# A change to a kernel

A Trainium2 kernel in Tile. Each change is traced through the code before it is run; then its result is given, and at the end why.

## The inputs

From the reference program:

~~~python
D_MODEL = 1024
BATCH = 1
SEQ = 1024
DEPTH = 1
N_META = 16
HEAD_DIM = 64
MIX_WIDTH = D_MODEL
W_A = MIX_WIDTH // 2
W_B = MIX_WIDTH - W_A
N_HEADS_A = W_A // HEAD_DIM
N_HEADS_B = W_B // HEAD_DIM
CONV_A_WIDTH = 3
CONV_B_WIDTH = 31
IN_PROJ_WIDTH = 3 * W_A + 2 * W_B
D_FF = ((8 * D_MODEL // 3 + 255) // 256) * 256
RMS_EPS = 1e-6
LN_EPS = 1e-5
kernel_name = "hybrid_shortconv_conformer_block"
_drawn_inputs = setup_inputs
def setup_inputs(seed: int = 0) -> dict:
    key = jax.random.key(seed)
    ks = jax.random.split(key, 20)
    f32 = jnp.float32
    def nrm(k, shape, scale):
        return jax.random.normal(k, shape, f32) * scale
    def gain(k, n):
        return jnp.ones((DEPTH, n), f32) + 0.05 * jax.random.normal(k, (DEPTH, n), f32)
    return {
        "x": jax.random.normal(ks[0], (BATCH, SEQ, D_MODEL), f32),
        "meta_tokens": nrm(ks[1], (N_META, D_MODEL), 1.0),
        "pre_mix_norm": gain(ks[2], D_MODEL),
        "w_in": nrm(ks[3], (DEPTH, D_MODEL, IN_PROJ_WIDTH), D_MODEL ** -0.5),
        "conv_a_w": nrm(ks[4], (DEPTH, CONV_A_WIDTH, W_A), CONV_A_WIDTH ** -0.5),
        "conv_b_w": nrm(ks[5], (DEPTH, CONV_B_WIDTH, W_B), CONV_B_WIDTH ** -0.5),
        "conv_b_bias": nrm(ks[6], (DEPTH, W_B), 0.02),
        "ln_b_gain": gain(ks[7], W_B),
        "ln_b_bias": nrm(ks[8], (DEPTH, W_B), 0.02),
        "w_out": nrm(ks[9], (DEPTH, MIX_WIDTH, D_MODEL), MIX_WIDTH ** -0.5),
        "post_mix_norm": gain(ks[10], D_MODEL),
        "pre_ffn_norm": gain(ks[11], D_MODEL),
        "w_gate": nrm(ks[12], (DEPTH, D_MODEL, D_FF), D_MODEL ** -0.5),
        "w_up": nrm(ks[13], (DEPTH, D_MODEL, D_FF), D_MODEL ** -0.5),
        "w_down": nrm(ks[14], (DEPTH, D_FF, D_MODEL), D_FF ** -0.5),
        "post_ffn_norm": gain(ks[15], D_MODEL),
    }
def setup_inputs(seed=0):
    import zlib
    import numpy as np
    out = dict(_drawn_inputs(seed))
    spreads = {}
    factors = {'conv_b_bias': 3.372, 'ln_b_bias': 6.503}
    for name, (base, spread) in spreads.items():
        noise = np.random.default_rng([zlib.crc32(name.encode()), seed]).standard_normal(out[name].shape)
        drawn = base * np.exp(spread * noise) if base else spread * noise
        out[name] = __import__('jax').numpy.asarray(drawn.astype(out[name].dtype))
    for name, factor in factors.items():
        out[name] = (out[name] * factor).astype(out[name].dtype)
    return out
~~~

## The kernel

This version passes the check below. Parts that the changes do not touch are left out, as marked.

~~~python
from contextlib import ExitStack
import concourse.bass as bass
import concourse.tile as tile
from concourse import mybir
from concourse.masks import make_identity
from concourse._compat import with_exitstack
F32 = mybir.dt.float32
F32R = mybir.dt.float32r
AF = mybir.ActivationFunctionType
ALU = mybir.AluOpType
PSUM = bass.MemoryType.PSUM
P = 128
D = 1024
SEQ = 1024
META = 16
PAD = 4
TT = PAD + META + SEQ
T3 = TT // 3
CA = 3
CB = 31
TC = SEQ + CA - 1
C3 = TC // 3
G0 = CB - 1 - META - PAD
DFF = 2816
KD = D // P
NF = DFF // P
NP = NF // 2
HALF = SEQ // 2
RMS_EPS = 1e-6
LN_EPS = 1e-5
RSCALE = -0.5
HEAD = (1, 8, 8, 8)
O_CA = 0
O_CB = O_CA + 4 * CA
O_CBB = O_CB + 4 * CB
O_LG = O_CBB + 4
O_LB = O_LG + 4
NPAR = O_LB + 4
LINE = 16
FILL = 104
NE = CB // 2 + 1
def lines(n):
    return -(-n // LINE) * LINE
@with_exitstack
def hybrid_block(ctx: ExitStack, tc: tile.TileContext, xT, x, w_first, w_in, w_out, w_gate, w_up, w_down, par, g_post, g_ffn, g_out, out):
    nc = tc.nc
    const = ctx.enter_context(tc.tile_pool(name="const", bufs=1))
    dram = ctx.enter_context(tc.tile_pool(name="dram", bufs=1, space=bass.MemoryType.DRAM))
    edge = ctx.enter_context(tc.tile_pool(name="edge", bufs=1, side="right"))
    edge.tile([P, 120], F32, name="edge")
    wp = ctx.enter_context(tc.tile_pool(name="wp", bufs=3))
    sm = ctx.enter_context(tc.tile_pool(name="sm", bufs=2))
    tp = ctx.enter_context(tc.tile_pool(name="tp", bufs=5))
    fill = ctx.enter_context(tc.tile_pool(name="fill", bufs=1))
    fill.tile([P, FILL], F32, name="fill")
    bp = ctx.enter_context(tc.tile_pool(name="bp", bufs=2))
    xs_ = ExitStack()
    xa = xs_.enter_context(tc.tile_pool(name="xa", bufs=8))
    p1 = ExitStack()
    gp = p1.enter_context(tc.tile_pool(name="gp", bufs=4))
    ct = p1.enter_context(tc.tile_pool(name="ct", bufs=2))
    fs = ExitStack()
    fp = fs.enter_context(tc.tile_pool(name="fp", bufs=1, side="right"))
    pa = ExitStack()
    aux = pa.enter_context(tc.tile_pool(name="aux", bufs=2, space=PSUM))
    px = ExitStack()
    ps1 = px.enter_context(tc.tile_pool(name="ps1", bufs=2, space=PSUM))
    order_ = ExitStack()
    order_.enter_context(tc.manual_schedule())
    ident = const.tile([P, P], F32, name="ident")
    ones = const.tile([P, P], F32R, name="ones")
    of = ones.bitcast(F32)
    nc.vector.memset(of, 1.0 / 512.0)
    pw = aux.tile([P, 512], F32, tag="a", name="warm")
    for n in (P,) * 7 + (P // 2,):
        nc.tensor.matmul(pw[:, :n], of, of[:, :n], start=True, stop=True)
    par_ = const.tile([P, lines(NPAR)], F32, name="pr")
    pr = par_[:, :NPAR]
    wsum = const.tile([P, 4, NE], F32, name="wsum")
    def big(name, dt=F32R, pool=None):
        return (pool or xg).tile([P, 4 * HALF], dt, tag="x", name=name)
    def row(pool, tag, name, n, dt=F32, **k):
        return pool.tile([P, n], dt, tag=tag, name=name, **k)
    def blocks(t):
        return t[:, : 4 * HALF].rearrange("p (a b) -> p a b", a=4)
    def mm3(o, lh, ll, rh, rl, start, stop, again=False):
        nc.tensor.matmul(o, lh, rh, start=start, stop=False, skip_group_check=again)
        nc.tensor.matmul(o, lh, rl, start=False, stop=False, skip_group_check=again)
        nc.tensor.matmul(o, ll, rh, start=False, stop=stop, skip_group_check=again)
# ... lines 90 to 92 left out
    def table(f):
        nc.scalar.activation(eps[:, 2:3], eps[:, 0:1], f)
    def rsqrt_n(ss, inv_n, e, n, name):
        v, s, t, r = (sm.tile([P, 16], F32, tag=c, name=f"{c}_{name}")[:, :n] for c in ("v", "s", "tt", "r"))
        at = eps[:, 0:1] if e == RMS_EPS else eps[:, 1:2]
        nc.scalar.activation(s, ss, AF.Abs_reciprocal_sqrt, scale=inv_n, bias=at)
        nc.vector.tensor_scalar(v, ss, inv_n, e, op0=ALU.mult, op1=ALU.add)
        nc.vector.tensor_tensor(t, s, s, op=ALU.mult)
        nc.vector.tensor_tensor(t, t, v, op=ALU.mult)
        nc.vector.scalar_tensor_tensor(r, t, 3.0, s, op0=ALU.subtract, op1=ALU.mult)
        return r
    xhb = [xa.tile([P, 2 * TT], F32R, tag="x", name=f"xh{j}").rearrange("p (a b) -> p a b", a=2) for j in range(4)]
    xlb = [xa.tile([P, 2 * TT], F32R, tag="x", name=f"xl{j}").rearrange("p (a b) -> p a b", a=2) for j in range(4)]
    xh = [xhb[k // 2][:, k % 2, :] for k in range(KD)]
    xl = [xlb[k // 2][:, k % 2, :] for k in range(KD)]
    UNITS = [(c, a) for a in range(1, 4) for c in "gv"] + [(c, a) for a in range(4) for c in "chb"]
    BASE = {"b": 0, "c": 4, "h": 8, "v": 12, "g": 16}
    raw_w, split_w = {}, {}
    def load_unit(u, cuts=(slice(0, D),)):
        ws = raw_w[u] = wp.tile([P, D], F32, tag="ws", name=f"ws_{u[0]}{u[1]}")
        for c in cuts:
            nc.sync.dma_start(ws[:, c], w_in[BASE[u[0]] + u[1]][:, c])
    def split_unit(u, eng=None):
        wh, wl = (wp.tile([P, D], F32R, tag=t, name=f"{t}_{u[0]}{u[1]}") for t in ("wh", "wl"))
        nc.scalar.copy(wh, raw_w[u])
        (eng or nc.gpsimd).tensor_tensor(wl, raw_w[u], wh.bitcast(F32), op=ALU.subtract)
        split_w[u] = [t.rearrange("p (k c) -> p k c", k=KD) for t in (wh, wl)]
    wu = {}
    def load_o(k):
        raw_w["o", k] = wp.tile([P, D], F32, tag="ws", name=f"ws_o{k}")
        nc.sync.dma_start(raw_w["o", k], w_out[k])
    def split_o(k, eng=None):
        if k in (3, 4):
            wu[k] = [held[k - 3][:, q, :] for q in range(2)]
        else:
            wu[k] = [wp.tile([P, D], F32R, tag=t, name=f"{t}_o{k}") for t in ("wh", "wl")]
        nc.scalar.copy(wu[k][0], raw_w["o", k])
        (eng or nc.vector).tensor_tensor(wu[k][1], raw_w["o", k], wu[k][0].bitcast(F32), op=ALU.subtract)
    def third(j):
        return slice(max(j * T3 - PAD, 0), (j + 1) * T3 - PAD)
    def load_x(k, cuts=(slice(None),)):
        t = row(gp, "g", f"xs{k}", G0 + TT)[:, G0 + PAD :] if k in (5, 6) else row(tp, "t", f"xs{k}", TT)[:, PAD:]
        for c in cuts:
            nc.sync.dma_start(t[:, c], xT[k][:, c])
        return t
    sa = [row(gp, "g", f"sa{j}", G0 + TT)[:, G0 + PAD :] for j in range(2)]
    def round_x(k, c=slice(None)):
        nc.scalar.activation(xh[k][:, PAD:][:, c], xs[k][:, c], AF.Copy, scale=mix[:, k : k + 1])
    def rest_x(k, c=slice(None)):
        nc.vector.scalar_tensor_tensor(xl[k][:, PAD:][:, c], xs[k][:, c], mix[:, k : k + 1], xh[k][:, PAD:][:, c].bitcast(F32), op0=ALU.mult, op1=ALU.subtract)
    def square_x(k):
        nc.scalar.activation(sa[k] if k < 2 else xs[k], xs[k], AF.Square)
    def add_x(k):
        nc.vector.tensor_tensor(sa[k % 2], sa[k % 2], xs[k], op=ALU.add)
    xs = {}
    FIRST = [("g", 0), ("v", 0), ("g", 1)]
    NU = len(FIRST) * P
    CUTS = [(0, 1), (1, 2), (2, 3), (3, 5), (5, 8)]
    raw_f = [bp.tile([P, 2 * SEQ], F32, tag="x", name=f"wf{i}") for i in range(2)]
    mix = raw_f[0][:, :KD]
    fh, fl = (fp.tile([P, KD * NU], F32R, tag=t, name=t) for t in ("fh", "fl"))
    for i, u in enumerate(FIRST):
        split_w[u] = [t.rearrange("p (k c) -> p k c", k=KD)[:, :, i * P : (i + 1) * P] for t in (fh, fl)]
    def first_raw(i):
        k0, k1 = CUTS[i]
        o = KD + k0 * NU if k0 < 5 else 0
        return raw_f[k0 // 5][:, o : o + (k1 - k0) * NU]
    def load_first(i, eng=None):
        k0, k1 = CUTS[i]
        if i:
            (eng or nc.sync).dma_start(first_raw(i), w_first[:, KD + k0 * NU : KD + k1 * NU])
        else:
            (eng or nc.sync).dma_start(raw_f[0][:, : KD + NU], w_first[:, : KD + NU])
    def split_first(i, lo=True, hi=True, eng=None):
        c = slice(CUTS[i][0] * NU, CUTS[i][1] * NU)
        if hi:
            (eng or nc.scalar.copy)(fh[:, c], first_raw(i))
        if lo:
            nc.vector.tensor_tensor(fl[:, c], first_raw(i), fh[:, c].bitcast(F32), op=ALU.subtract)
# ... lines 172 to 220 left out
    nc.vector.tensor_tensor(sa[0], sa[0], sa[1], op=ALU.add)
    def mm_k(p, w, k, t0, n, parts):
        for j in range(parts) if isinstance(parts, int) else parts:
            ts_ = slice(t0 + j * n, t0 + (j + 1) * n)
            mm3(p[:, j, :n], w[0][:, k], w[1][:, k], xh[k][:, ts_], xl[k][:, ts_], k == 0, k == KD - 1)
    pu = {(c, 0): ps1.tile([P, 3, 512], F32, tag="p", name=f"p_{c}0") for c in "gv"}
    pg1 = aux.tile([P, 512], F32, tag="a", name="p_g1a")
    def mm_first(u, k, parts=(0, 1, 2)):
        p = pg1.rearrange("p (a b) -> p a b", a=1) if u == FIRST[2] else pu[u]
        mm_k(p, split_w[u], k, 0, T3, (0,) if u == FIRST[2] else parts)
# ... lines 231 to 243 left out
    def three(t):
        return t.rearrange("p (a b) -> p a b", a=3)
# ... lines 246 to 256 left out
    def root_x():
        ss = pu["v", 1] = ps1.tile([P, 3, 512], F32, tag="p", name="p_v1")
# ... lines 259 to 274 left out
    def gate(a):
        sg[a] = row(tp, "t", f"sg{a}", TT)
        if a == 1:
            nc.vector.tensor_tensor(sg[a][:, :T3], pg1[:, :T3], rB[:, :T3], op=ALU.mult)
        j = a == 1
        nc.vector.tensor_tensor(three(sg[a])[:, j:], pu["g", a][:, j:, :T3], rB3[:, j:], op=ALU.mult)
        nc.scalar.activation(sg[a], sg[a], AF.Sigmoid)
        nc.gpsimd.tensor_tensor(sg[a], sg[a], rB, op=ALU.mult)
    def new_g(a):
        eo = row(gp, "g", f"g{a}", G0 + TT).rearrange("p (r n) -> p r n", r=2)
        nc.gpsimd.memset(eo[:, :, : G0 // 2], 0.0)
        gpad[a] = eo[:, 0], eo[:, 1]
        return eo[:, :, G0 // 2 :]
    def value(a):
        o3 = new_g(a)
        n = T3 // 2
        for i in range(3):
            nc.vector.tensor_tensor(o3[:, :, i * n : (i + 1) * n], pu["v", a][:, i, :T3].rearrange("p (n r) -> p r n", r=2), three(sg[a])[:, i].rearrange("p (n r) -> p r n", r=2), op=ALU.mult)
    zt = [bp.tile([P, 2, SEQ], F32, tag="x", name=f"z{a}") for a in range(2)]
# ... lines 294 to 296 left out
    def halves_of(a):
        return z[a][:, :HALF], z[a][:, HALF:]
    def conv_head(a, between=None):
        if HEAD[a] > 1:
            ze, zo = halves_of(a)
            o = gpad[a][1]
            nc.scalar.activation(zo, o[:, :HALF], AF.Identity, scale=wc(a, 0), bias=pr[:, O_CBB + a : O_CBB + a + 1])
            for i in range(1, HEAD[a]):
                t = ct.tile([P, HALF], F32, tag="ct", name=f"ct{a}{i}")
                nc.scalar.activation(t, o[:, i : i + HALF], AF.Copy, scale=wc(a, i))
                nc.gpsimd.tensor_tensor(zo, zo, t, op=ALU.add)
                if between and i == 4:
                    between()
    dd = {}
    def differences(a):
        e, o = gpad[a]
        dd[a] = ct.tile([P, (G0 + TT) // 2], F32, tag="d", name=f"d{a}")
        nc.gpsimd.tensor_tensor(dd[a], e, o, op=ALU.subtract)
        nc.gpsimd.tensor_tensor(e[:, 1:], e[:, 1:], o[:, :-1], op=ALU.subtract)
    def taps(src, w, first, n, init, acc, out):
        for i in range(first, n):
            nc.vector.scalar_tensor_tensor(out if i == n - 1 else acc, src[:, i : i + HALF], w(i), init if i == first else acc, op0=ALU.mult, op1=ALU.add)
            yield
    def by_turns(*gens):
        gens = list(gens)
        while gens:
            for g in gens[:]:
                if next(g, None) is None and g.gi_frame is None:
                    gens.remove(g)
                else:
                    yield
    def conv(a):
        e, o = gpad[a]
        ze, zo = halves_of(a)
        both = aux.tile([P, 512], F32, tag="a", name=f"ac{a}")
        if HEAD[a] > 1:
            nc.scalar.copy(both, zo)
        else:
            nc.scalar.activation(both, o[:, :HALF], AF.Identity, scale=wc(a, 0), bias=pr[:, O_CBB + a : O_CBB + a + 1])
        yield from taps(o, lambda i: wc(a, i), HEAD[a], NE, both, both, both)
        ae = aux.tile([P, 512], F32, tag="a", name=f"ae{a}")
        yield from by_turns(taps(dd[a], lambda i: wb(a, 2 * i), 0, NE, both, ae, ze), taps(e[:, 1:], lambda i: wb(a, 2 * i + 1), 0, NE - 1, both, both, zo))
    def all_taps():
        for a in range(4):
            yield from conv(a)
    conv_taps = all_taps()
    def tap(n):
        for i in range(n):
            next(conv_taps, None)
# ... lines 346 to 352 left out
    def after_c(a):
        cs[a] = row(tp, "t", f"cs{a}", TT)[:, :TC]
        nc.scalar.copy(three(cs[a]), pu["c", a][:, :, :C3])
        side_of(a).tensor_tensor(cs[a], cs[a], rC, op=ALU.mult)
    def after_h(a):
        nc.vector.tensor_tensor(three(cs[a]), pu["h", a][:, :, :C3], three(cs[a]), op=ALU.mult)
        cv[a] = row(tp, "t", f"cv{a}", TT)[:, :SEQ]
        nc.scalar.activation(cv[a], cs[a][:, 0:SEQ], AF.Copy, scale=wa(a, 0))
        for j in range(1, CA):
            u = row(tp, "t", f"u{a}{j}", TT)[:, :SEQ]
            nc.scalar.activation(u, cs[a][:, j : j + SEQ], AF.Copy, scale=wa(a, j))
            side_of(a).tensor_tensor(cv[a], cv[a], u, op=ALU.add)
        side_of(a).tensor_tensor(cv[a], cv[a], rS, op=ALU.mult)
    def after_b(a):
        y = big(f"y{a}", pool=rp)
        yh[a], yl[a] = y[:, :SEQ], y[:, SEQ:]
        for q in range(2):
            s = slice(q * HALF, (q + 1) * HALF)
            nc.vector.tensor_tensor(cv[a][:, s], pu["b", a][:, q, :], cv[a][:, s], op=ALU.mult)
        nc.scalar.copy(yh[a], cv[a])
        if a < 3:
            tap(3)
            rest_y(a)
    def rest_y(a):
        nc.vector.tensor_tensor(yl[a], cv[a], yh[a].bitcast(F32), op=ALU.subtract)
    after = {"g": gate, "v": value, "c": after_c, "h": after_h, "b": after_b}
    GEO = {"g": (0, T3, 3), "v": (0, T3, 3), "c": (T0 - CA + 1, C3, 3), "h": (T0 - CA + 1, C3, 3), "b": (T0, HALF, 2)}
    LN = [(hf, a) for hf in range(2) for a in range(4)]
    hs_ = [slice(hf * HALF, (hf + 1) * HALF) for hf in range(2)]
    ln = {}
    def add_up(srcs, mids, outs):
        for q in range(3):
            for hf in range(2):
                nc.vector.tensor_tensor(outs[hf] if q == 2 else mids[hf], srcs(hf, 0) if q == 0 else mids[hf], srcs(hf, q + 1), op=ALU.add)
    def two_parts(ts, hs, ls):
        for t, h, l in zip(ts, hs, ls):
            nc.scalar.copy(h, t)
            nc.vector.tensor_tensor(l, t, h.bitcast(F32), op=ALU.subtract)
    def mean(ps, hs, ls):
        for p, h, l in zip(ps, hs, ls):
            nc.tensor.matmul(p, ones, h, start=True, stop=False)
            nc.tensor.matmul(p, ones, l, start=False, stop=True)
    def ln_sum():
        ln["zs"] = [ct.tile([P, HALF], F32, tag="ct", name=f"zs{hf}") for hf in range(2)]
        ln["sp"] = [aux.tile([P, 512], F32, tag="a", name=f"zp{hf}") for hf in range(2)]
        add_up(lambda hf, a: z[a][:, hs_[hf]], ln["sp"], ln["zs"])
        ln["zh"] = [ct.tile([P, (G0 + TT) // 2], F32R, tag="d", name=f"zh{hf}")[:, :HALF] for hf in range(2)]
        zl = row(gp, "g", "zl", G0 + TT, F32R)
        ln["zl"] = [zl[:, c] for c in hs_]
        two_parts(ln["zs"], ln["zh"], ln["zl"])
    def ln_mean():
        ln["pm"] = [aux.tile([P, 512], F32, tag="a", name=f"pm{hf}") for hf in range(2)]
# ... lines 405 to 411 left out
        ln["sp"] = [aux.tile([P, 512], F32, tag="a", name=f"qp{hf}") for hf in range(2)]
        ln["sh"], ln["sl"] = [[ct.tile([P, n], F32R, tag=t, name=f"s{c}{hf}")[:, :HALF] for hf in range(2)] for c, t, n in (("h", "d", (G0 + TT) // 2), ("l", "ct", HALF))]
        add_up(lambda hf, a: ln["sq"][hf, a], ln["sp"], [ln["sq"][hf, 0] for hf in range(2)])
        two_parts([ln["sq"][hf, 0] for hf in range(2)], ln["sh"], ln["sl"])
    def ln_var():
        ln["pv"] = [aux.tile([P, 512], F32, tag="a", name=f"pv{hf}") for hf in range(2)]
        mean(ln["pv"], ln["sh"], ln["sl"])
        for hf in range(2):
            s, s2, pv = ln["sq"][hf, 1], ln["sq"][hf, 2], ln["pv"][hf]
            nc.scalar.activation(s, pv, AF.Abs_reciprocal_sqrt, bias=eps[:, 1:2])
            nc.scalar.activation(s2, s, AF.Square)
            nc.vector.scalar_tensor_tensor(s2, pv, LN_EPS, s2, op0=ALU.add, op1=ALU.mult)
            nc.vector.scalar_tensor_tensor(pv, s2, 3.0, s, op0=ALU.subtract, op1=ALU.mult)
        table(AF.Silu)
    def ln_apply():
        for a in range(4):
            for hf in range(2):
                zz = z[a][:, hs_[hf]]
                nc.vector.scalar_tensor_tensor(zz, zz, RSCALE, ln["pv"][hf], op0=ALU.mult, op1=ALU.mult)
            nc.scalar.activation(z[a], z[a], AF.Silu, scale=pr[:, O_LG + a : O_LG + a + 1], bias=pr[:, O_LB + a : O_LB + a + 1])
    gB = {}
    def gains():
        for name, src in (("post", g_post), ("ffn", g_ffn)):
            t = row(tp, "t", f"gB_{name}", TT)[:, :D]
            nc.sync.dma_start(t, src.broadcast_to([P, D]))
            gB[name] = t
    def scale_gains():
        for t in gB.values():
            nc.scalar.mul(t, t, RSCALE)
    def start_g():
        root_x()
        nc.gpsimd.tensor_tensor(r2, rB, rB, op=ALU.mult)
        nc.vector.tensor_tensor(sg[0], sg[0], rB, op=ALU.mult)
        nc.scalar.activation(sg[0], sg[0], AF.Sigmoid)
        nc.vector.tensor_tensor(sg[0], sg[0], rB, op=ALU.mult)
        o3 = new_g(0)
        nc.vector.tensor_tensor(o3, vs.rearrange("p (n r) -> p r n", r=2), sg[0].rearrange("p (n r) -> p r n", r=2), op=ALU.mult)
        differences(0)
    def some(*fs):
        return lambda: [f() for f in fs]
    def begin(a, n, between=None):
        def f():
            differences(a)
            tap(n)
            conv_head(a, between)
        return f
    taps_ = {1: 13, 3: 14, 5: 14, 7: 16, 9: 10, 10: 16, 11: 14}
    LEAD_IN = {i: (lambda n=n: tap(n)) for i, n in taps_.items()}
    LEAD_IN.update({2: begin(1, 14), 4: begin(2, 14, lambda: split_unit(UNITS[6])), 6: some(lambda: conv_head(3), lambda: tap(14)), 8: some(lambda: differences(3), lambda: tap(14))})
    LEAD_IN.update({12: lambda: tap(40), 13: ln_sum, 16: ln_apply, 17: gains})
    AT = {(0, 2): start_g, (14, 1): ln_mean, (15, 3): ln_var}
    for i, u in enumerate(UNITS):
# ... lines 464 to 478 left out
        if u not in pu:
            pu[u] = ps1.tile([P, 3, 512], F32, tag="p", name=f"p_{u[0]}{u[1]}")
# ... lines 481 to 484 left out
        if i == 0:
            fs.close()
            ya = ExitStack()
            rp = ctx.enter_context(tc.tile_pool(name="rp", bufs=4, side="right", reuse_waits="tile"))
# ... lines 489 to 497 left out
    xg = ctx.enter_context(tc.tile_pool(name="xg", bufs=8, reuse_waits="tile"))
    se = ctx.enter_context(tc.tile_pool(name="se", bufs=2))
    p2 = ExitStack()
    hp = p2.enter_context(tc.tile_pool(name="hp", bufs=3))
    jp = ya.enter_context(tc.tile_pool(name="jp", bufs=2))
    banks = [ctx.enter_context(tc.tile_pool(name=f"b{i}", bufs=1, space=PSUM, reuse_waits="tile")) for i in range(8)]
    def bank(i, name):
        return banks[i].tile([P, 512], F32, tag="p", name=name)
    OUT_BANKS = [(2, 3), (7, 4), (5, 6)]
    held = [xg.tile([P, 2, D], F32R, tag="x", name=f"w_o{k}") for k in (3, 4)]
# ... lines 508 to 518 left out
    hd = [dram.tile([P, D], F32, tag=f"hd{i}", name=f"hd{i}") for i in range(KD)]
    def leave_psum(i, p, s1, col):
        jk = jp.tile([P, D], F32, tag="jk", name=f"jk{i}", bufs=3)
        for q in range(2):
            d = slice(q * 512, (q + 1) * 512)
            sq = jp.tile([P, 512], F32, tag="sq", name=f"sq{i}{q}")
            nc.scalar.activation(sq, p[q], AF.Square, accum_out=s1[:, 4 * q + col : 4 * q + col + 1])
            nc.vector.tensor_tensor(jk[:, d], p[q], gB["post"][:, d], op=ALU.mult)
        return jk
    raw = {}
    def residual_x(i):
        h = hp.tile([P, D], F32, tag="h", name=f"h{i}")
        nc.sync.dma_start(h, x[i * P : (i + 1) * P, :])
        return h
    def norms(grp, left, s1, hs, between=None, first=None, parts=False):
        n_ = len(grp)
        v = sm.tile([P, 16], F32, tag="s2", name=f"pm{grp[0]}")
        nc.vector.tensor_tensor(v[:, :n_], s1[:, 0:n_], s1[:, 4 : 4 + n_], op=ALU.add)
        r = rsqrt_n(v[:, :n_], 1.0 / D, RMS_EPS, n_, f"pm{grp[0]}")
        if first:
            first()
        v2 = sm.tile([P, 16], F32, tag="s2", name=f"pf{grp[0]}")
        n = {}
        for q, i in enumerate(grp):
            nc.vector.scalar_tensor_tensor(hs[i], left[i], r[:, q : q + 1], hs[i], op0=ALU.mult, op1=ALU.add)
            n[i] = row(tp, "t", f"hn{i}", TT)[:, :D]
            nc.scalar.activation(n[i], hs[i], AF.Square, accum_out=v2[:, q : q + 1])
            nc.sync.dma_start(hd[i], hs[i])
        if between:
            between()
        r = rsqrt_n(v2[:, :n_], 1.0 / D, RMS_EPS, n_, f"pf{grp[0]}")
        last = [lambda q=q, i=i: nc.vector.scalar_tensor_tensor(n[i], hs[i], r[:, q : q + 1], gB["ffn"], op0=ALU.mult, op1=ALU.mult) for q, i in enumerate(grp)]
        if parts:
            return n, last
        for f in last:
            f()
        return n
    def turn(i, n, at=(0, 1)):
        c = slice((i % 4) * P, (i % 4 + 1) * P)
        for q in range(2):
            pt = bank(at[q], f"pt{i}_{q}")
            for k in range(4):
                nc.tensor.transpose(pt[:, k * P : (k + 1) * P], n[:, (4 * q + k) * P : (4 * q + k + 1) * P], ident)
            p4 = pt.rearrange("p (a b) -> p a b", a=4)
            nc.scalar.copy(raw[q, i // 4][:, :, c], p4)
    xd = {i: dram.tile([P, D], F32, tag=f"xd{i}", name=f"xd{i}") for i in range(6)}
    def send(i, n, t):
        nc.vector.transpose(t.rearrange("p (j k q) -> p j k q", j=4, k=8), n.rearrange("p (k j q) -> p j k q", k=8, j=4))
        nc.sync.dma_start(xd[i], t)
    def fetch(i, n):
        for j in range(4):
            src = xd[i].rearrange("(i r) (j x) -> j r i x", i=4, j=4)[j]
            nc.sync.dma_start(n[32 * j : 32 * j + 32].rearrange("r (i x) -> r i x", i=4), src)
    def receive(i, n):
        c = slice((i % 4) * P, (i % 4 + 1) * P)
        split4 = lambda t: t[:, :, c].rearrange("p k (i q) -> p k i q", i=4)
        for q in range(2):
            n4 = n.rearrange("p (i k q) -> p k i q", i=4, k=8)[:, 4 * q : 4 * q + 4]
            if q == 0 and i < 4:
                nc.scalar.copy(split4(B11[0]), n4)
                nc.vector.tensor_tensor(split4(B11[1]), n4, split4(B11[0]).bitcast(F32), op=ALU.subtract)
            nc.scalar.copy(split4(raw[q, i // 4]), n4)
    st = None
    free = [5, 6, 7, 4, 0, 1, 2, 3]
    def piece(name):
        return st.tile([P, 512], F32, tag="s", name=name)
    def add(o, a, b, eng=None):
        (eng or nc.vector).tensor_tensor(o, a, b, op=ALU.add)
    def sub(o, a, b, eng=None):
        (eng or nc.vector).tensor_tensor(o, a, b, op=ALU.subtract)
    def mul(o, a, b, eng=None):
        (eng or nc.vector).tensor_tensor(o, a, b, op=ALU.mult)
    n_ops = [0]
    def operand_hi(src, name, place=None):
        pool, tag = place or (wp, ("wh", "wl")[n_ops[0] % 2])
        t = pool.tile([P, 2, 512], F32R, tag=tag, name=f"op_{name}", bufs=3)
        if not place:
            n_ops[0] += 1
        nc.scalar.copy(t[:, 0, :], src)
        return t
    def halves(f, o, a, b):
        for h in range(2):
            s = slice(2 * h, 2 * h + 2)
            f(o[:, s, :], a[:, s, :], b[:, s, :])
    names = ("A11", "A12", "A22", "S1", "S2", "S3", "S4")
    gd = {n: [dram.tile([P, 2, 512], F32R, tag=f"gd{n}_{j}", name=f"gd{n}_{j}") for j in range(NP)] for n in names}
    class Pair:
        def __init__(self, j):
            self.j, self.u, self.pb, self.at, self.v = j, {}, {}, {}, {}
            if j > 2:
                for i in range(2):
                    self.load(i)
        def load(self, i, ms=(0, 1)):
            j = self.j
            for m, src in [(m, (w_gate, w_up)[m]) for m in ms]:
                if i == 1 or ((m, j % 2) == (0, 0) if j > 1 else (m, j) == (1, 1)):
                    t = row(tp, "t", f"u{j}{m}{i}", TT)[:, :D]
                else:
                    t = wp.tile([P, D], F32, tag="ws", name=f"u{j}{m}{i}")
                nc.sync.dma_start(t, src[i * NP + j])
                self.u[m, i] = t
        def a_side(self, n, m):
            a11, a12 = self.u[m, 0][:, :512], self.u[m, 0][:, 512:]
            if n not in (1, 2):
                a21, a22 = self.u[m, 1][:, :512], self.u[m, 1][:, 512:]
            if n == 1:
                s = a11
            elif n == 6:
                add(a21, a21, a22)
                sub(a11, a21, a11)
                s = a11
            elif n == 2:
                s = a12
            elif n == 5:
                s = a21
            elif n == 7:
                sub(a21, a22, a11)
                s = a21
            elif n == 3:
                sub(a12, a12, a11)
                s = a12
            else:
                s = a22
            return s
        def product(self, n, ops):
            where = {1: "x1", 2: "x1", 6: "y1", 5: "y2", 7: "x2", 4: "x2", 3: "y3"}[n]
            for m in range(2):
                if n not in (2, 4):
                    self.at[where, m] = free.pop(0)
                    self.pb[where, m] = bank(self.at[where, m], f"{where}{self.j}{m}")
                p = self.pb[where, m]
                ks = [slice(k * P, (k + 1) * P) for k in range(4)]
                if n == 6 and self.j == 0:
                    for q, (l, r) in enumerate(((0, 0), (1, 0), (0, 1))):
                        for k in range(4):
                            nc.tensor.matmul(p, ops[m][:, l, ks[k]], X[n][r][:, k, :], start=q == 0 and k == 0, stop=q == 2 and k == 3)
                    continue
                for k in range(4):
                    mm3(p, ops[m][:, 0, ks[k]], ops[m][:, 1, ks[k]], X[n][0][:, k, :], X[n][1][:, k, :], n not in (2, 4) and k == 0, k == 3, n in (2, 4))
            def left():
                for m in range(2):
                    self.leave(n, m, self.pb[where, m])
                    if n not in (1, 7):
                        free.append(self.at[where, m])
            return left
        def leave(self, n, m, p):
            v, j = self.v, self.j
            if n == 1:
                v["U2", m] = piece(f"U2{j}{m}") if j % 2 else se.tile([P, 512], F32, tag="s", name=f"U2{j}{m}")
                nc.scalar.copy(v["U2", m], p)
            elif n == 6:
                add(v["U2", m], p, v["U2", m])
            elif n == 2:
                if m == 0:
                    v["G11"] = piece(f"G11{j}")
                    nc.scalar.activation(v["G11"], p, AF.Silu)
                else:
                    mul(v["G11"], p, v["G11"])
            elif n == 5:
                v["U4", m] = piece(f"U4{j}{m}")
                add(v["U4", m], p, v["U2", m])
            elif n == 7:
                v["C22", m] = piece(f"C22{j}{m}")
                add(v["C22", m], p, v["U4", m])
                self.glu("C22", m)
            elif n == 3:
                add(v["U4", m], p, v["U4", m])
                self.glu("U4", m)
            else:
                add(v["U2", m], p, v["U2", m])
                self.glu("U2", m)
                if m == 1 and 1 < j < NP - 1:
                    self.sums(nc.gpsimd)
        def glu(self, c, m):
            v = self.v
            if m == 0:
                nc.scalar.activation(v[c, 0], v[c, 0], AF.Silu)
            else:
                mul(v[c, 0], v[c, 0], v[c, 1], None if self.j < 2 or (self.j, c) == (NP - 1, "U2") else nc.gpsimd)
        def split(self, *names):
            for name in names:
                t, o = self.v.pop(name), gd[name][self.j]
                hi = HI[0][:, n_hi[0] % 4, :]
                n_hi[0] += 1
                nc.scalar.copy(hi, t)
                sub(t.bitcast(F32R), t, hi.bitcast(F32))
                nc.sync.dma_start(o[:, 0, :].bitcast(F32), hi.bitcast(F32))
                nc.sync.dma_start(o[:, 1, :].bitcast(F32), t)
        def sums(self, eng=None):
            v = self.v
            v["A11"], v["A12"], v["S3"], v["A22"] = v["G11"], v["U2", 0], v["U4", 0], v["C22", 0]
            v["S1"] = piece(f"GS1{self.j}")
            add(v["S1"], v["S3"], v["A22"], eng)
            sub(v["S3"], v["A11"], v["S3"], eng)
            v["S2"] = piece(f"GS2{self.j}")
            sub(v["S2"], v["S1"], v["A11"], eng)
            v["S4"] = piece(f"GS4{self.j}")
            sub(v["S4"], v["A12"], v["S2"], eng)
            for k in [k for k in v if k not in names]:
                del v[k]
    def group(grp, ks, at):
        pm = {i: [bank(b, f"po{i}{q}") for q, b in enumerate(OUT_BANKS[j])] for j, i in enumerate(grp)}
        def mm(i, k):
            c = slice(i * P, (i + 1) * P)
            for q in range(2):
                d = slice(q * 512, (q + 1) * 512)
                mm3(pm[i][q], yh[k][:, c], yl[k][:, c], wu[k][0][:, d], wu[k][1][:, d], k == ks[0], k == ks[-1])
        for s, k in enumerate(ks[:-2]):
            at.get(s, lambda: None)()
            for i in grp:
                mm(i, k)
        at.get(6, lambda: None)()
        for i in grp:
            for k in ks[-2:]:
                mm(i, k)
        s1 = sm.tile([P, 16], F32, tag="s1", name=f"s1_{grp[0]}")
        return s1, {i: leave_psum(i, pm[i], s1, q) for q, i in enumerate(grp)}
    def ahead(k=None, n=None):
        def f():
            if k is not None:
                split_o(k)
            if n is not None:
                load_o(n)
        return f
    up, middle = list(range(KD)), [5, 6, 7, 3, 4, 0, 1, 2]
    load_o(4)
    hs = {i: residual_x(i) for i in (0, 1, 2)}
    pairs = {j: Pair(j) for j in range(3)}
    s1, left = group((0, 1, 2), up, {0: ahead(3, 5), 1: ahead(4, 6), 2: lambda: [ahead(5, 7)(), scale_gains(), table(AF.Abs_reciprocal_sqrt)], 3: ahead(6, 0), 4: ahead(7, 1), 6: ahead(None, 2)})
    B11 = [blocks(big(f"B11{j}", pool=bp)) for j in "hl"]
    for q in range(2):
        raw[q, 0] = blocks(big(f"raw{q}0", F32))
    hn = norms((0, 1, 2), left, s1, hs)
    for i in range(3):
        send(i, hn[i], left[i])
    for i in range(3):
        fetch(i, hn[i])
    def turns(*grp, at=(0, 1)):
        return lambda: [turn(i, hn.pop(i), at if q else (0, 1)) for q, i in enumerate(grp)]
    def back(i):
        return lambda: receive(i, hn.pop(i))
    hs = {i: residual_x(i) for i in (3, 4, 5)}
    s1, left = group((3, 4, 5), middle, {1: ahead(0, 5), 2: ahead(1, 6), 3: lambda: [ahead(2, 7)(), back(0)()], 4: back(1), 5: back(2)})
    hn, last_mul = norms((3, 4, 5), left, s1, hs, parts=True)
    def turned(i):
        t = big(f"xt{i}", F32, rp)[:, :D]
        send(i, hn[i], t)
    last_mul[0]()
    turned(3)
    last_mul[1]()
    n_hi = [0]
    X = {1: B11}
    def t1_sum(i):
        c = slice(i * P, (i + 1) * P)
        r11, r12 = raw[0, 0], raw[0, 1]
        sub(r11[:, :, c], r12[:, :, c], r11[:, :, c])
    def t2_sum(i):
        c = slice(i * P, (i + 1) * P)
        sub(T2r[:, :, c], r22[:, :, c], r11[:, :, c])
    def t2_hi(i):
        c = slice(i * P, (i + 1) * P)
        nc.scalar.copy(X[6][0][:, :, c], T2r[:, :, c])
    def t2_lo(i):
        c = slice(i * P, (i + 1) * P)
        sub(X[6][1][:, :, c], T2r[:, :, c], X[6][0][:, :, c].bitcast(F32))
    def split_lo(o, src):
        for h in range(2):
            s = slice(2 * h, 2 * h + 2)
            sub(o[1][:, s, :], src[:, s, :], o[0][:, s, :].bitcast(F32))
    def pair(name, pools):
        return [blocks(big(f"{name}{j}", pool=p)) for j, p in zip("hl", pools)]
    def copy_hi(o, src):
        for h in range(2):
            s = slice(2 * h, 2 * h + 2)
            nc.scalar.copy(o[0][:, s, :], src[:, s, :])
# ... lines 794 to 796 left out
    LEAD = 2
    def a_high(s, *places):
        if s >= len(order) or s in made:
            return
        j, n = order[s]
        if j > 1 and n == 1 and j + 1 < NP:
            pairs[j + 1] = Pair(j + 1)
        src = sums.pop(s, None) or [pairs[j].a_side(n, m) for m in range(2)]
        made[s] = [operand_hi(src[m], f"{n}_{j}{m}", places[m] if places else None) for m in range(2)]
        high[s] = src
    def a_low(s):
        for m, src in enumerate(high.pop(s, ())):
            sub(made[s][m][:, 1, :], src, made[s][m][:, 0, :].bitcast(F32))
    def a_side(s, *places):
        a_high(s, *places)
        a_low(s)
    def step1():
        ahead(5)()
        last_mul[2]()
    def step2():
        split_o(6)
        pairs[0].load(0)
        fetch(3, hn[3])
        turned(4)
    def step3():
        split_o(7)
        pairs[1].load(0, (0,))
        turned(5)
    def early():
        for q in range(2):
            raw[q, 1] = blocks(big(f"raw{q}1", F32))
        pairs[1].load(0, (1,))
        for i in (4, 5):
            fetch(i, hn[i])
        back(3)()
        a_side(0)
        a_side(1, (hp, "h"), (jp, "jk"))
        X[2] = pair("B21", (rp, rp))
        copy_hi(X[2], raw[1, 0])
        split_lo(X[2], raw[1, 0])
    hs = {i: residual_x(i) for i in (6, 7)}
    s1, left = group((6, 7), up, {1: step1, 2: step2, 3: step3, 6: early})
    r11, r21, r12, r22 = raw[0, 0], raw[1, 0], raw[0, 1], raw[1, 1]
    T2r = blocks(big("T2r", F32))
    results = {s: pairs[order[s][0]].product(order[s][1], made.pop(s)) for s in range(2)}
    def between():
        pairs[0].load(1)
        results[0]()
        a_side(2)
    turned_back = hn
    hn = norms((6, 7), left, s1, hs, between, lambda: [receive(i, turned_back.pop(i)) for i in (4, 5)])
    del left, hs
    table(AF.Silu)
    ya.close()
    p2.close()
    rq = ctx.enter_context(tc.tile_pool(name="rq", bufs=1, side="right", reuse_waits="tile"))
    st = ctx.enter_context(tc.tile_pool(name="st", bufs=11, reuse_waits="tile"))
    X[6] = pair("T2", (rq, None))
    a_side(3)
    for f in (t1_sum, t2_sum, t2_hi, t2_lo):
        for i in range(2):
            f(i)
    def t1():
        X[5] = pair("T1", (None, rp))
        copy_hi(X[5], r11)
        split_lo(X[5], r11)
    def t3():
        halves(sub, r12, r22, r12)
        X[7] = pair("T3", (rp, None))
        T4.append(blocks(big("T4l")))
        copy_hi(X[7], r12)
        split_lo(X[7], r12)
    def b22():
        T4.append(blocks(big("T4h")))
        X[3] = pair("B22", (None, None))
        copy_hi(X[3], r22)
        split_lo(X[3], r22)
    def t4():
        l, h = T4
        X[4] = h, l
        halves(sub, r21, r21, T2r)
        copy_hi(X[4], r21)
        split_lo(X[4], r21)
        HI.append(blocks(big("HI")))
    HI, T4 = [], []
    WB = {}
    last_gain = []
    def load_b(b, g):
        n_ = min(4, NP - 4 * g)
        pool = {(0, 0): bp, (0, 1): bp, (0, 2): rq, (1, 0): rp, (2, 1): rp, (2, 2): rp, (3, 1): rp}.get((b, g))
        t = WB[b, g] = blocks(big(f"wb{b}{g}", F32, pool))
        src = w_down[4 * g : 4 * g + n_, :, b // 2, b % 2 * 512 : (b % 2 + 1) * 512]
        for k in range(n_) if b == 0 else (slice(0, n_),):
            nc.sync.dma_start(t[:, k, :], src[k]) if b == 0 else nc.scalar.dma_start(t[:, k, :], src.rearrange("j p c -> p j c"))
    def load_pair(j, i):
        return lambda: pairs[j].load(i)
# ... lines 893 to 897 left out
    def load(n, an, j, tag):
        if (n, j) not in loads:
            if n == 4 and j >= NP - 2:
                if not late_a:
                    late_a.append(blocks(big("a4")))
                k = 2 * (j - NP + 2)
                loads[n, j] = late_a[0][:, k : k + 2, :]
            else:
                loads[n, j] = wp.tile([P, 2, 512], F32R, tag=tag, name=f"a{n}_{j}")
            nc.gpsimd.dma_start(loads[n, j], gd[an][j])
    for s, (j, n) in enumerate(order):
        if s < 2:
            continue
        done = pairs[j].product(n, made.pop(s))
        if s == 2:
            results.pop(1)()
            turns(6, 7, at=(2, 3))()
            sums[4] = [pairs[0].a_side(6, m) for m in range(2)]
        if s == len(order) - 1:
            load(1, "A11", 2, "ws")
            load(1, "A11", 3, "wh")
        if s > 2:
            a_high(s + LEAD)
        results.pop(s - 1, lambda: None)()
        if s == 2:
            for f in (t1_sum, t2_sum):
                for i in range(2, 4):
                    f(i)
            a_side(4)
            for f in (t2_hi, t2_lo):
                for i in range(2, 4):
                    f(i)
        if s == len(order) - 3:
            for q in range(2):
                load(1, "A11", q, "ws")
        for f in extra.get(s, ()):
            f()
        a_low(s + LEAD)
        if s in (13, 16):
            pairs[s == 16].sums()
        if s in first_splits:
            pairs[first_splits[s][0]].split(*first_splits[s][1:])
        elif j > 2:
            pairs[j - 1].split(*later_splits.get(n, ()))
        if (j, n) == (NP - 1, 2):
            last_gain.append(row(tp, "t", "gB_out", TT)[:, :D])
            nc.scalar.dma_start(last_gain[0], g_out.broadcast_to([P, D]))
        if j == NP - 1:
            for b, g in {6: ((0, 0), (0, 1)), 2: ((0, 2),), 5: ((1, 0),), 7: ((1, 1),)}.get(n, ()):
                load_b(b, g)
        results[s] = last = done
    rest = {3: "A11", 7: "S1", 14: "A12", 18: "S2", 25: "S3", 27: "S4", 29: "A22"}
    gO = last_gain[0]
    g0, g1 = gO[:, :512], gO[:, 512:]
    hold = {}
    def keep(n, pool):
        if n not in hold:
            hold[n] = blocks(big(n, F32, pool))
        return hold[n]
    free += [i for i in range(8) if i not in free]
    QX = [bank(free[i], f"qx{i}") for i in range(4)]
    QY = [bank(free[4 + i], f"qy{i}") for i in range(4)]
    ssq = [[sm.tile([P, 16], F32, tag="sp", name=f"sp{t}{dh}", bufs=4) for dh in range(2)] for t in range(2)]
    def squares(i, dh, src):
        jk = piece(f"jo{i}{dh}")
        nc.scalar.activation(jk, src, AF.Square, accum_out=ssq[i // 4][dh][:, i % 4 : i % 4 + 1])
    hr = {}
    def residual(ti):
        hr[ti] = row(tp, "t", f"hr{ti}", TT)[:, :D]
        (nc.scalar if ti < 4 else nc.sync).dma_start(hr[ti], hd[ti])
    def scale(ti, r, y, q):
        dq = slice(q * 512, (q + 1) * 512)
        nc.vector.scalar_tensor_tensor(y, y, r, hr[ti][:, dq], op0=ALU.mult, op1=ALU.add)
        nc.sync.dma_start(out[ti * P : (ti + 1) * P, dq], y)
    def use_b(b, g):
        for j in range(4 * g, min(4 * g + 4, NP)):
            wd[j][b] = WB[b, g][:, j % 4, :]
    work, made = [], {}
    later_b = {3: (1, 2), 12: (2, 0), 14: (2, 1), 16: (2, 2), 19: (3, 0), 21: (3, 1), 23: (3, 2)}
    def down(n, an, bside, banks, begin, leave, held=2):
        for j in range(NP - held):
            work.append([n, j, an, bside, [(banks[i], i, j, begin and j == 0, False, not begin, None) for i in range(4)]])
        for j in range(NP - held, NP - 1):
            work.append([n, j, an, bside, []])
        work.append([n, NP - 1, an, bside, [(banks[i], i, j, False, j == NP - 1, not begin, leave) for i in range(4) for j in range(NP - held, NP)]])
    AHEAD = 4
    def load_step(s):
        if s < len(work):
            n, j, an = work[s][:3]
            load(n, an, j, ("ws", "wh")[s // 3 % 2])
    ready = {}
    def bsum(s):
        if s < len(work):
            ready[s] = work[s][3](work[s][1])
    def sides(s):
        bsum(s + 1)
        if s < len(work):
            n, j = work[s][:2]
            b = ready.pop(s)
            if (n, j) not in made:
                side(n, j, b)
    def side(n, j, b):
        if n == 4 and j >= NP - 6:
            k = j - NP + 6
            if k % 2 == 0:
                late_b.append(blocks(big(f"db{n}_{j}", pool=(bp, bp, rp)[k // 2])))
            t = late_b[-1][:, k % 2 * 2 : k % 2 * 2 + 2, :]
        else:
            t = wp.tile([P, 2, 512], F32R, tag="wl", name=f"db{n}_{j}")
        nc.scalar.copy(t[:, 0, :], b)
        sub(t[:, 1, :], b, t[:, 0, :].bitcast(F32))
        made[n, j] = t
# ... lines 1010 to 1057 left out
    after = []
    def in_place(f, o, a, b):
        def made(j):
            f(wd[j][o], wd[j][a], wd[j][b])
            return wd[j][o]
        return made
    def leave5(i, p):
        nc.scalar.copy(keep("E5", None)[:, i, :], p)
    def leave1(i, p):
        nc.scalar.copy(keep("E1", None)[:, i, :], p)
    def leave2(i, p):
        squares(i, 0, p)
        mul(keep("D11", None)[:, i, :], p, g0)
    def leave6(i, p):
        E1, E5 = hold["E1"], hold["E5"]
        add(E1[:, i, :], p, E1[:, i, :])
        sub(E5[:, i, :], E1[:, i, :], E5[:, i, :])
    def leave7(i, p):
        t = keep("D22", None)[:, i, :]
        add(t, p, hold["E1"][:, i, :])
        add(p, p, hold["E5"][:, i, :])
        squares(4 + i, 1, t)
        return lambda: mul(t, t, g1)
    def finish3():
        tot = sm.tile([P, 16], F32, tag="tot", name="tot0")
        add(tot[:, :4], ssq[0][0][:, :4], ssq[0][1][:, :4])
        r = rsqrt_n(tot[:, :4], 1.0 / D, RMS_EPS, 4, "out0")
        def one(ti):
            for q, t in enumerate(("D11", "E1")):
                scale(ti, r[:, ti : ti + 1], hold[t][:, ti, :], q)
            residual(4 + ti)
        after.extend([lambda ti=ti: one(ti) for ti in range(4)])
    def leave3(i, p):
        t = hold["E1"][:, i, :]
        add(t, p, t)
        squares(i, 1, t)
        if i == 3:
            after.append(finish3)
        return lambda: mul(t, t, g1)
    def finish4(rest):
        for f in rest:
            f()
        known = sm.tile([P, 16], F32, tag="tot", name="known")
        nc.vector.tensor_scalar(known[:, :4], ssq[1][1][:, :4], 1.0 / D, RMS_EPS, op0=ALU.mult, op1=ALU.add)
        for i in range(4):
            p, y, c = QX[i], hold["E5"][:, i, :], slice(i, i + 1)
            squares(4 + i, 0, p)
            v, s, t, r = (sm.tile([P, 16], F32, tag=n, name=f"{n}_out{4 + i}")[:, :1] for n in ("v", "s", "tt", "r"))
# ... lines 1106 to 1125 left out
_OUT = (1, SEQ, D)
def kernel(**inputs):
# ... lines 1128 to 1131 left out
    def cols(v, n):
        v = v.reshape(-1, n, P)
        return np.transpose(v, (2, 1, 0)).reshape(P, -1)
# ... lines 1135 to 1146 left out
    def units(w, n):
        return w.reshape(KD, P, n, P).transpose(2, 1, 0, 3).reshape(n, P, D)
    w_in_u = units(a["w_in"][0], 20)
    first = np.stack([w_in_u[u].reshape(P, KD, P) for u in (16, 12, 17)], axis=2).reshape(P, -1)
# ... lines 1151 to 1166 left out
    args = [nc.dram_tensor(k, v.shape, mybir.dt.from_np(v.dtype), kind="ExternalInput").ap() for k, v in arrays.items()]
    args.append(nc.dram_tensor("out", (SEQ, D), F32, kind="ExternalOutput").ap())
# ... lines 1169 to 1173 left out
~~~

## The check

Each version is built for the chip and then run in the instruction-level simulator with its race detector on. The run must end, and the outputs must be finite and agree with the reference within bounds. A version can fail by a data race, a semaphore race, a deadlock, NaN or inf, wrong values, a read of memory that it has not written, or a refusal by the build. The simulator fills memory that was never written with NaN and refuses most reads of bytes that still belong to an earlier tile. Tile gives a tile its slot at its first write; tiles of one tag take their slots in the order in which the code first writes them, while other ready work may be reordered; a deadlock over slots is found when the kernel is built.

## Change 1, to the kernel above

~~~diff
--- before.py
+++ after.py
@@ -122,11 +122,15 @@
         raw_w["o", k] = wp.tile([P, D], F32, tag="ws", name=f"ws_o{k}")
         nc.sync.dma_start(raw_w["o", k], w_out[k])
     def split_o(k, eng=None):
+        split_o_hi(k)
+        split_o_lo(k, eng)
+    def split_o_hi(k):
         if k in (3, 4):
             wu[k] = [held[k - 3][:, q, :] for q in range(2)]
         else:
             wu[k] = [wp.tile([P, D], F32R, tag=t, name=f"{t}_o{k}") for t in ("wh", "wl")]
         nc.scalar.copy(wu[k][0], raw_w["o", k])
+    def split_o_lo(k, eng=None):
         (eng or nc.vector).tensor_tensor(wu[k][1], raw_w["o", k], wu[k][0].bitcast(F32), op=ALU.subtract)
     def third(j):
         return slice(max(j * T3 - PAD, 0), (j + 1) * T3 - PAD)
@@ -561,7 +565,7 @@
                 nc.tensor.transpose(pt[:, k * P : (k + 1) * P], n[:, (4 * q + k) * P : (4 * q + k + 1) * P], ident)
             p4 = pt.rearrange("p (a b) -> p a b", a=4)
             nc.scalar.copy(raw[q, i // 4][:, :, c], p4)
-    xd = {i: dram.tile([P, D], F32, tag=f"xd{i}", name=f"xd{i}") for i in range(6)}
+    xd = {i: dram.tile([P, D], F32, tag=f"xd{i}", name=f"xd{i}") for i in range(5)}
     def send(i, n, t):
         nc.vector.transpose(t.rearrange("p (j k q) -> p j k q", j=4, k=8), n.rearrange("p (k j q) -> p j k q", k=8, j=4))
         nc.sync.dma_start(xd[i], t)
@@ -600,6 +604,7 @@
         for h in range(2):
             s = slice(2 * h, 2 * h + 2)
             f(o[:, s, :], a[:, s, :], b[:, s, :])
+    late = []
     names = ("A11", "A12", "A22", "S1", "S2", "S3", "S4")
     gd = {n: [dram.tile([P, 2, 512], F32R, tag=f"gd{n}_{j}", name=f"gd{n}_{j}") for j in range(NP)] for n in names}
     class Pair:
@@ -655,8 +660,10 @@
                     continue
                 for k in range(4):
                     mm3(p, ops[m][:, 0, ks[k]], ops[m][:, 1, ks[k]], X[n][0][:, k, :], X[n][1][:, k, :], n not in (2, 4) and k == 0, k == 3, n in (2, 4))
-            def left():
+            def left(parts=(0, 1)):
                 for m in range(2):
+                    if (0 if n == 1 or (n, m) == (2, 0) else 1) not in parts:
+                        continue
                     self.leave(n, m, self.pb[where, m])
                     if n not in (1, 7):
                         free.append(self.at[where, m])
@@ -694,7 +701,10 @@
             if m == 0:
                 nc.scalar.activation(v[c, 0], v[c, 0], AF.Silu)
             else:
-                mul(v[c, 0], v[c, 0], v[c, 1], None if self.j < 2 or (self.j, c) == (NP - 1, "U2") else nc.gpsimd)
+                if self.j < 2:
+                    late.append(lambda: mul(v[c, 0], v[c, 0], v[c, 1]))
+                else:
+                    mul(v[c, 0], v[c, 0], v[c, 1], None if (self.j, c) == (NP - 1, "U2") else nc.gpsimd)
         def split(self, *names):
             for name in names:
                 t, o = self.v.pop(name), gd[name][self.j]
@@ -754,18 +764,11 @@
     for i in range(3):
         fetch(i, hn[i])
     def turns(*grp, at=(0, 1)):
-        return lambda: [turn(i, hn.pop(i), at if q else (0, 1)) for q, i in enumerate(grp)]
+        return lambda: [turn(i, hn.pop(i), at if q or len(grp) == 1 else (0, 1)) for q, i in enumerate(grp)]
     def back(i):
         return lambda: receive(i, hn.pop(i))
     hs = {i: residual_x(i) for i in (3, 4, 5)}
     s1, left = group((3, 4, 5), middle, {1: ahead(0, 5), 2: ahead(1, 6), 3: lambda: [ahead(2, 7)(), back(0)()], 4: back(1), 5: back(2)})
-    hn, last_mul = norms((3, 4, 5), left, s1, hs, parts=True)
-    def turned(i):
-        t = big(f"xt{i}", F32, rp)[:, :D]
-        send(i, hn[i], t)
-    last_mul[0]()
-    turned(3)
-    last_mul[1]()
     n_hi = [0]
     X = {1: B11}
     def t1_sum(i):
@@ -810,41 +813,61 @@
     def a_side(s, *places):
         a_high(s, *places)
         a_low(s)
+    def turned(i):
+        send(i, hn[i], big(f"xt{i}", F32, rp)[:, :D])
+    def between_5():
+        split_o_lo(5)
+        pairs[0].load(0, (0,))
     def step1():
-        ahead(5)()
-        last_mul[2]()
+        pairs[1].load(0, (1,))
+        n, muls = norms((3, 4, 5), left, s1, hs, between_5, lambda: split_o_hi(5), True)
+        hn.update(n)
+        muls[0]()
+        turned(3)
+        hn_muls.extend(muls[1:])
     def step2():
         split_o(6)
-        pairs[0].load(0)
+        pairs[0].load(0, (1,))
         fetch(3, hn[3])
-        turned(4)
+        for f in hn_muls:
+            f()
     def step3():
         split_o(7)
         pairs[1].load(0, (0,))
-        turned(5)
+        turned(4)
+        for i in (6, 7):
+            hs[i] = residual_x(i)
+    def step4():
+        X[2] = pair("B21", (rp, rp))
+        b21_hi(slice(0, 3 * P))
+    def b21_hi(c):
+        nc.scalar.copy(X[2][0][:, :, c], raw[1, 0][:, :, c])
+    def b21_lo(c):
+        sub(X[2][1][:, :, c], raw[1, 0][:, :, c], X[2][0][:, :, c].bitcast(F32))
     def early():
         for q in range(2):
             raw[q, 1] = blocks(big(f"raw{q}1", F32))
-        pairs[1].load(0, (1,))
-        for i in (4, 5):
-            fetch(i, hn[i])
+        a_side(0)
+        b21_lo(slice(0, 3 * P))
         back(3)()
-        a_side(0)
+        b21_hi(slice(3 * P, 4 * P))
+        b21_lo(slice(3 * P, 4 * P))
+        turns(5, at=(5, 6))()
+        fetch(4, hn[4])
         a_side(1, (hp, "h"), (jp, "jk"))
-        X[2] = pair("B21", (rp, rp))
-        copy_hi(X[2], raw[1, 0])
-        split_lo(X[2], raw[1, 0])
-    hs = {i: residual_x(i) for i in (6, 7)}
-    s1, left = group((6, 7), up, {1: step1, 2: step2, 3: step3, 6: early})
+    hn_muls = []
+    s1, left = group((6, 7), up, {1: step1, 2: step2, 3: step3, 4: step4, 6: early})
     r11, r21, r12, r22 = raw[0, 0], raw[1, 0], raw[0, 1], raw[1, 1]
     T2r = blocks(big("T2r", F32))
     results = {s: pairs[order[s][0]].product(order[s][1], made.pop(s)) for s in range(2)}
     def between():
         pairs[0].load(1)
-        results[0]()
-        a_side(2)
-    turned_back = hn
-    hn = norms((6, 7), left, s1, hs, between, lambda: [receive(i, turned_back.pop(i)) for i in (4, 5)])
+        a_low(2)
+    def first():
+        a_high(2)
+        back(4)()
+    hn.update(norms((6, 7), left, s1, hs, between, first))
+    results.pop(0)()
     del left, hs
     table(AF.Silu)
     ya.close()
@@ -917,8 +940,10 @@
             load(1, "A11", 2, "ws")
             load(1, "A11", 3, "wh")
         if s > 2:
+            left = results.pop(s - 1)
+            left((0,))
             a_high(s + LEAD)
-        results.pop(s - 1, lambda: None)()
+            left((1,))
         if s == 2:
             for f in (t1_sum, t2_sum):
                 for i in range(2, 4):
@@ -933,6 +958,9 @@
         for f in extra.get(s, ()):
             f()
         a_low(s + LEAD)
+        for f in late:
+            f()
+        late.clear()
         if s in (13, 16):
             pairs[s == 16].sums()
         if s in first_splits:
~~~

### Trace

1. The hunks in order.
 - `split_o` becomes `split_o_hi` + `split_o_lo` (tags wh, wl, ws).
 - `xd` shrinks to 5 DRAM tiles.
 - `late` is a new list of deferred muls.
 - `left(parts)` filters the PSUM leaves by (n, m).
 - `glu` for j < 2 appends to `late`.
 - `turns` honours `at` for a single tile.
 - `norms((3,4,5))` moves into `step1`.
 - `turned` and the loads of pairs 0 and 1 move (tags t, ws, rp x).
 - `residual_x(6)` and `residual_x(7)` move to `step3` (tag h).
 - X[2] is filled in `step4` and `early`.
 - Tile 5 goes through PE banks 5 and 6.
 - `results[0]` runs after `norms((6,7))`, and `a_high(2)`/`a_low(2)` are parted.
 - The main loop splits `left` round `a_high` and drains `late`.

2. Names. Does `step1` see the right `left`, `s1` and `hs`? It runs inside `group((6, 7), ...)`, before the assignment `s1, left = group(...)` completes, so they belong to tiles 3, 4, 5. `hn_muls = []` stands before that call. `hn` is the dict of group (0,1,2), emptied by `back(0..2)`, then filled by `hn.update(n)`. `del left, hs` comes after the last use of both, and the loop rebinds `left`. No name is unset.

3. Tag wh/wl, 3 slots. In `middle`, o0, o1, o2 are the last three written. `split_o_hi(5)` runs in `step1` at s=1, after the k=0 matmuls in the code, so it takes o0's slot. o6 follows k=1 and o7 follows k=2. `a_side(0)` in `early` takes o5's slots after k=5, and `a_high(2)` takes o6's after the group. The order of first writes is unchanged.

4. Tag ws, 3 slots: o5, o6, o7. `between_5` does `split_o_lo(5)` and then loads u000, into o5's slot after both its readers. u010 comes after `split_o(6)` and u100 after `split_o(7)`. Every `u[m, 0]` has a writer before `a_side(0)` or `a_side(1)`: m=1 of pair 1 is loaded at the top of `step1`. Nothing is missing.

5. Tag t, 5 slots. gB_post and gB_ffn are live through group (6,7), and hn0..2 are released by `back(0..2)`. New order: u110, hn3, hn4, hn5. After u110, hn3 and hn4 all five slots are full, so hn5 must wait. Which release can serve it?
 - u110 is still read by later products of pair 1. Their operands need wh/wl slots behind product 0, which needs B11's column 3 from hn3.
 - hn3 and hn4 need `r` from `v2`, which includes hn5's own square.
 - gB_ffn needs the same `r`.
 - gB_post is last read by `leave_psum(7, ...)`.

6. Can `leave_psum(7)` go before hn5's square? It needs the group's matmuls: wu[5..7] (step 3), ws loads with free slots, and banks (2,3) and (7,4), released by leaves 3 and 4. Its jk tile follows jk3, jk4, jk5, the operand of step 1 (m=1) and jk6. jk3..jk5 are released after `hs[i] = left*r + hs`, which uses the first `r` only. The operand of step 1 (m=1) is copied from u110, already loaded. None of this depends on hn5, so with other ready work allowed ahead, gB_post's slot frees and hn5 proceeds late. If the scalar and vector queues kept code order here, the square of hn5 would stall for ever, because vector's `rsqrt_n` on `v2` stands ahead of the leave.

7. Is code order kept here? `order_` enters `tc.manual_schedule()` on its own stack, and its close is not printed. The passing kernel gives a hint. It called `turned(3)` before group (6,7), and that needs a fifth rp slot while y0..y3 are live, yet `yh[0]` is read later by that very group. It also loaded u110 in `early` as a sixth tile of tag t, before `back(3)`. Those slots are released only by work written later. A strict trace-order allocator could hardly have passed that, though per-engine order with waits would have served. The hint favours free scheduling without proving it.

8. Tag t onward: hn6 takes hn3's slot after `back(3)`, and hn7 and u001 take those of hn4 (`back(4)` in `first`) and hn5 (transposed in `early`). u011 takes gB_ffn's after the last muls. No release there waits on the tile that wants it.

9. Tag h, 3 slots: h6 and h7 follow h3 and h4, whose last reads are the muls of steps 1 and 2. The step 1 operand follows h5, read by `hn_muls`. Tag x of rp, 4 slots: xt3, xt4, B21h, B21l follow y0..y3, last read at k=0..3, and `step4` stands after k=3. Dropping xt5 only eases it.

10. X[2]: columns 0..383 of raw[1,0] come from `back(0..2)`, and `b21_hi`/`b21_lo` cover them. Columns 384..511 are handled after `back(3)()`. Together they make 512, so product 2 reads no gap. B11 column 3 also comes from `back(3)`, before product 0.

11. Tile 5: `turn(5, ...)` writes `raw[q, 1]` columns 128..255, whose tiles are created at the top of `early`. Banks 5 and 6 held pm[5], left before. Product 0 then pops 5 and 6 from `free`, after the copies. The transpose is fp32 through `ident` into full 2 KiB banks. `xd` is now used for 0..4 only, and 5 is no longer sent.

12. Operands for `a_high(2)`: order[2] is not printed. `sums[4]` is for pair 0's product 6, and X[2] is built for the next products, so n=2 fits. It reads `u[m, 0][:, 512:]`, loaded in steps 1 and 2. `pairs[0].load(1)` is not needed for it.

13. `results.pop(0)()` copies the x1 banks to U2 before the loop issues product 2 on those banks, so U2 holds product 1 alone. The j=0 tile is in `se`, so the later `st` is not needed. At s=2 `results.pop(1)` was already taken, and from s=3 on `results[s-1]` exists.

14. `left` parts: n=1 leaves both m in part 0, n=2 gives m=0 then m=1, and the others use part 1. Each (n, m) runs once, and `free` is appended in the same order with no pop between.

15. `late`: the lambda keeps `v` and `c`. It is drained in the same trip, before `sums()` at 13 and 16 and before any split. For `C22`, `U4` and `U2` the product is thus made before its reader.

16. Weighing. Values, names and banks hold. The riskiest access is hn5's slot. It has a release, gB_post after `leave_psum(7, ...)`, reachable if ready work may pass the blocked square. If queue order is fixed there, the build finds a deadlock. The old code's own reliance on later-written releases tips the forecast to a pass, with deadlock as the alternative.

Verdict before the run: it passes the check (chance of passing: 58 in 100).

### Result

The version deadlocked.

~~~text
DeadlockException: Deadlock detected!
Tile hn5_2860 (needed by I-2861, InstActivation from kernel.py::549) is waiting for a slot of tag 't' of pool 'tp' (bufs=5); all of that tag's slots are held by gB_ffn_2128, gB_post_2126, hn3_2852, hn4_2856, u110_2834.
If the tiles on a line above must be live at the same time, raise bufs= for their tag or give some of them another tag.
  line 1197, in kernel: with tile.TileContext(nc, schedule_with_timeline_sim=True) as tc:
~~~

## Trying a fix

Step 5 found this fault: `hn5_2860` finds all five slots of tag `t` held by the tiles listed there, with `u110_2834` ahead of it. Step 6 wrongly counts on passing the blocked square. `u110` must be loaded after `hn5`, taking `hn3`'s slot.

~~~diff
--- before.py
+++ after.py
@@ -820,5 +820,4 @@
         pairs[0].load(0, (0,))
     def step1():
-        pairs[1].load(0, (1,))
         n, muls = norms((3, 4, 5), left, s1, hs, between_5, lambda: split_o_hi(5), True)
         hn.update(n)
@@ -851,4 +850,5 @@
         b21_lo(slice(0, 3 * P))
         back(3)()
+        pairs[1].load(0, (1,))
         b21_hi(slice(3 * P, 4 * P))
         b21_lo(slice(3 * P, 4 * P))
~~~

With both gains held, hn3, hn4 and hn5 fill the remaining three slots. `back(3)` frees hn3 before u110 is loaded, and `a_side(1)` reads u110 later. hn5, gB_post and hn4 then serve hn6, hn7 and u001; u011 gets gB_ffn after the last muls. The load precedes `fetch(4)` on the sync queue and waits for nothing behind it. The remaining risk is a second fault in the untested rest of the change, such as the deferred muls against left-out lines. Chance of passing: 82 in 100.

The patched version passed the check.

The run confirms that the patch cures the fault; the patched version was not run on a chip. It gives up loading `u110` ahead of the norms: the load now also waits for a slot freed after them. Loading at the top of `early`, as the passing kernel did, is another place, not tried. "taking `hn3`'s slot" is not a requirement: any slot released after `hn5`'s first write would serve, if its release does not stand behind work that the load of `u110` holds up. The run does not show which one was used. Nor is loading `u110` after `hn5` the only way out: the message also names more slots or another tag, neither of which was tried.

## Why change 1 failed

The rule that decides is the one stated with the check: a slot is taken at first write, in code order within a tag, and here every release that could serve `hn5` stands behind its own square. In-order issue on the stalled engines is the likely reason that no later reader ran ahead. Before the change, `norms((3, 4, 5), ...)` stood ahead of the group and of `early`, where `u110` was loaded.

On a chip. The build stops while the instructions are being ordered, so no program exists and nothing reaches a chip.

The trace in hindsight. Step 5 listed the right holders, and step 6 named the outcome under fixed queue order. It still closed the case on "with other ready work allowed ahead", although the printed `order_.enter_context(tc.manual_schedule())` had no printed close, so that escape was never established. Its "None of this depends on hn5" also left out the tensor engine: in `early`, `turns(5, at=(5, 6))()` transposes `hn5` ahead, in code, of the k = 6 and k = 7 matmuls that `leave_psum(7, ...)` needs.

Step 7 took weak evidence as a tie-breaker. The old `u110` was also a sixth tile, but its load is a DMA on the sync queue. `back(3)` works on the scalar and vector engines from a `fetch(3, hn[3])` written earlier, so it need not pass the waiting load. The old `turned(3)` waited for a y tile that tensor-engine matmuls release. Both cases fit in-order engines, as step 7 itself half admitted.

In the changed code the waiting write is a Square on the scalar engine, and through `v2` it also holds up the vector engine. Step 16 ranked the pass above the deadlock on that hint. The patched version moves only the load and passes, so the check found no second fault behind this one.

To carry over. When a first write in a shared tag moves ahead of others, count the slots held at each first write that now follows it. Where all are held, look for a release that does not need the waiting write and, where engines keep code order, does not stand behind work that this write holds up.
